# A change to a kernel

A Trainium2 kernel in raw Bass. Each change is traced through the code before it is run; then its result is given, and at the end why.

## The inputs

From the reference program:

~~~python
D_MODEL = 2048
BATCH = 1
SEQ = 256
DEPTH = 2
CHUNK = 64
N_MIXERS = 2
Q_BLOCK = 128
MLA_HEADS = 16
QK_NOPE = 128
QK_ROPE = 64
V_HEAD = 128
Q_LORA = 512
KV_LORA = 512
ROPE_THETA = 10000.0
MLA_QK = QK_NOPE + QK_ROPE
MLA_WIDTH = MLA_HEADS * V_HEAD
MLA_IN = Q_LORA + KV_LORA + QK_ROPE + MLA_WIDTH
ML_HEADS = 8
ML_QK = 128
ML_V = 256
ML_QK_WIDTH = ML_HEADS * ML_QK
ML_WIDTH = ML_HEADS * ML_V
CONV_W = 4
ML_IN = 2 * ML_QK_WIDTH + 2 * ML_WIDTH + 2 * ML_HEADS + ML_WIDTH
ALPHA = (2 * DEPTH) ** 0.25
BETA = (8 * DEPTH) ** -0.25
EPS = 1e-6
N_A_LAYERS = DEPTH // 2
N_B_LAYERS = DEPTH - N_A_LAYERS
HG_KDIM = 128
HG_HEADS = D_MODEL // HG_KDIM
HG_VDIM = D_MODEL // HG_HEADS
HG_FDIM = HG_HEADS * HG_KDIM
HG_BLOCK = CHUNK // 4
FOX_HDIM = 128
FOX_HEADS = D_MODEL // FOX_HDIM
FORGET_BIAS_INIT = 2.0
_drawn_inputs = setup_inputs
def setup_inputs(seed=0):
    out = dict(first_inputs(seed))
    for name, value in second_inputs(seed + 1).items():
        if name != "x":
            out[name + "_2"] = value
    return out
def setup_inputs(seed=0):
    import zlib
    import numpy as np
    out = dict(_drawn_inputs(seed))
    spreads = {}
    factors = {'mla_q_norm': 8.0,
     'mla_kv_norm': 8.0,
     'ml_conv_b': 3.538,
     'ml_head_norm': 8.0,
     'a_out_norm_w_2': 4.509,
     'kv_norm_w_2': 4.888,
     'kv_f_bias_2': 2.694,
     'k_norm_w_2': 8.0,
     'b_norm_w_2': 4.725,
     'b_q_norm_w_2': 8.0,
     'b_out_norm_w_2': 6.076}
    for name, (base, spread) in spreads.items():
        noise = np.random.default_rng([zlib.crc32(name.encode()), seed]).standard_normal(out[name].shape)
        drawn = base * np.exp(spread * noise) if base else spread * noise
        out[name] = __import__('jax').numpy.asarray(drawn.astype(out[name].dtype))
    for name, factor in factors.items():
        out[name] = (out[name] * factor).astype(out[name].dtype)
    return out
~~~

## The kernel

This version passes the check below. Parts that the changes do not touch are left out, as marked.

~~~python
from contextlib import ExitStack
import numpy as np
import concourse.bass as bass
from concourse import mybir
F32 = mybir.dt.float32
F32R = mybir.dt.float32r
I32 = mybir.dt.int32
U8 = mybir.dt.uint8
ALU = mybir.AluOpType
ACT = mybir.ActivationFunctionType
AX = mybir.AxisListType.X
P = 128
T = 256
TB = T // P
D = 2048
KT = D // P
COLS = 512
KU = 2
RAW = 8
SPLIT = 4
NARROW = 64
LAG = 3
EPS = 1e-6
# ... lines 24 to 27 left out
QH = NOPE + ROPE
THETA = 10000.0
# ... lines 30 to 36 stand in the diff
        self.it, self.per = 0, 0
    def mark(self, ins):
        ins.then_inc(self.sem, 1)
        self.n += 1
    def sync(self):
        self.eng.wait_ge(self.sem, self.n + self.it * self.per)
    def then(self, ins):
        self.mark(ins)
        self.sync()
    def enter(self, it, per):
        self.it, self.per, self.start = it, per, self.n
# ... lines 48 to 51 left out
        self.it, self.per = 0, 0
def build(nc, a, out):
    with ExitStack() as ctx:
        sb = lambda name, shape, dt=F32: ctx.enter_context(nc.sbuf_tensor(name, shape, dt))
        sem = lambda name: ctx.enter_context(nc.semaphore(name))
        x_res = sb("x_res", [P, TB, D])
        wraw = sb("wraw", [P, RAW, KU, COLS])
        whi = sb("whi", [P, SPLIT, KU, COLS], F32R)
        wlo = sb("wlo", [P, SPLIT, KU, COLS], F32R)
        TA = (sb("ta_hi", [P, KT, T], F32R), sb("ta_lo", [P, KT, T], F32R))
        TBf = (sb("tb_hi", [P, KT, T], F32R), sb("tb_lo", [P, KT, T], F32R))
        ident = sb("ident", [P, P])
# ... lines 64 to 69 stand in the diff
        nrm = sb("nrm", [P, TB, 4])
        sm = sb("sm", [P, 64])
        eps_col = sm[:, 58:59]
        mask = sb("mask", [P, 384])
        posi = sb("posi", [P, TB], I32)
        lvl = sb("lvl", [P, 7, 64], U8)
        gbias = sb("gbias", [16, 2])
        ARENA = 14080
        arena = sb("arena", [P, ARENA])
        acc = ctx.enter_context(nc.psum_tensor("acc", [P, 2, TB, COLS], F32))
        ps = ctx.enter_context(nc.psum_tensor("ps", [P, 4, COLS], F32))
        ps2 = lambda b: ps[:, b:b + 2, :].rearrange("p a n -> p (a n)")
        class Carve:
# ... lines 83 to 94 left out
        w_loaded = [sem(f"w_loaded{i}") for i in range(RAW)]
        w_high = sem("w_high")
        w_low = sem("w_low")
        w_used = sem("w_used")
        out_b0 = sem("out_b0")
        out_b1 = sem("out_b1")
        x_in = [sem(f"x_in{b}") for b in range(TB)]
        par_in = sem("par_in")
        bias_in = sem("bias_in")
        const_ok = sem("const_ok")
        pool_own, act_own, dve_own = sem("pool_own"), sem("act_own"), sem("dve_own")
        col_pe, col_ok = sem("col_pe"), sem("col_ok")
        rope_arg, rope_ok = sem("rope_arg"), sem("rope_ok")
        tr_src = sem("tr_src")
        half_used = sem("half_used")
        ident_ok = sem("ident_ok")
        tr_pe = sem("tr_pe")
        tr_tmp = sem("tr_tmp")
# ... lines 113 to 119 stand in the diff
                        "a_w_out_2",
                        "kv_w_2", "b_w_in_2", "b_w_out_2")}
        OUT_VIEWS = [Wv[k] for k in ("mla_w_out", "ml_w_out", "a_w_out_2", "b_w_out_2")]
        def first(it):
            return isinstance(it, int) and it == 0
# ... lines 125 to 137 left out
        UNIT, TILE = {}, {}
# ... lines 139 to 158 left out
        phase("l0_out", out_tiles("mla_w_out"), 1)
# ... lines 160 to 164 left out
        phase("l1_out", out_tiles("ml_w_out"), 1)
# ... lines 166 to 174 left out
        def high(act, name, p, it=0):
            tiles = PHD[name][1]
            k, q = places(tiles)[p]
            w, nu, n = tiles[k][4], units(tiles), UNIT[name] + p
# ... lines 179 to 182 left out
        def low(dve, name, p, it=0):
            tiles = PHD[name][1]
            k, q = places(tiles)[p]
            w, nu, n = tiles[k][4], units(tiles), UNIT[name] + p
# ... lines 187 to 189 left out
        def products(pe, name, p, src, it=0, blocks=(0, 1)):
            tiles = PHD[name][1]
            k, q = places(tiles)[p]
            w, kt, nu, n, tt = tiles[k][4], tiles[k][1], units(tiles), UNIT[name] + p, TILE[name] + k
            if q == 0 and tt >= 2:
                for b in blocks:
                    pe.wait_ge((out_b0, out_b1)[b], tt - 1 + len(tiles) * it)
            pe.wait_ge(w_low, n + 1 + nu * it)
            if w <= NARROW:
                for j in range(KU):
                    o = acc[0:w, tt % 2, 0, 0:T]
                    hi, lo, kk = src(k, q + j)
                    wh, wl = whi[:, n % SPLIT, j, 0:w], wlo[:, n % SPLIT, j, 0:w]
                    nc.tensor.matmul(o, wh, hi[:, kk, :], start=q + j == 0, stop=False)
                    nc.tensor.matmul(o, wl, hi[:, kk, :], start=False, stop=False)
                    m = nc.tensor.matmul(o, wh, lo[:, kk, :], start=False, stop=q + j == kt - 1)
                m.then_inc(w_used, 1)
                return
            for j in range(KU):
                for b in blocks:
                    o = acc[:, tt % 2, b, 0:w]
                    hi, lo, kk = src(k, q + j)
                    xh, xl = hi[:, kk, b * P:(b + 1) * P], lo[:, kk, b * P:(b + 1) * P]
                    wh, wl = whi[:, n % SPLIT, j, 0:w], wlo[:, n % SPLIT, j, 0:w]
                    first, end = q + j == 0, q + j == kt - 1
                    nc.tensor.matmul(o, xh, wh, start=first, stop=False)
                    nc.tensor.matmul(o, xh, wl, start=False, stop=False)
                    m = nc.tensor.matmul(o, xl, wh, start=False, stop=end)
            if blocks[-1] == TB - 1:
                m.then_inc(w_used, 1)
            elif end:
                m.then_inc(half_used, 1)
        def first_products(pe, name, src, turned):
            if PHD[name][1][0][4] <= NARROW:
                for p in range(SPLIT):
                    pe.wait_ge(tr_lo, turned - 4 + p // 2 + 1)
                    products(pe, name, p, src)
                return
            for b in range(TB):
                for p in range(SPLIT):
                    if p % 2 == 0:
                        pe.wait_ge(tr_lo, turned - 8 + 4 * b + p // 2 + 1)
                    products(pe, name, p, src, 0, (b,))
        def last_products(pe, name, src):
            nu = length(name)
# ... lines 235 to 240 stand in the diff
        def result(name, k, b, rows):
            w, bank = PHD[name][1][k][4], (TILE[name] + k) % 2
            return acc[0:rows, bank, 0, b * P:(b + 1) * P] if w <= NARROW else acc[:, bank, b, 0:w]
        def evac_act(act, name, k, dst, it=0):
            tile_done(act, name, k, it)
            nc.scalar.activation(dst, result(name, k, 0, dst.shape[0]), ACT.Copy).then_inc(out_b0, 1)
        def evac_dve(dve, name, k, dst, it=0):
# ... lines 248 to 251 left out
        def landed(eng, name, k, it=0):
# ... lines 253 to 255 left out
        def carried(name):
            nu = length(name)
            return {e + LAG - nu: k for k, e in enumerate(ends(name)) if e + LAG >= nu}
        def length(name):
            return units(PHD[name][1])
        def late(name, at):
            return min(at + LAG, length(name) - 1)
        def step(eng, split, evac, name, p, it=0, prev=None):
            split(eng, name, p, it)
# ... lines 265 to 271 stand in the diff
                evac(name, k, it)
        class Turn:
            def __init__(self):
                self.n, self.w = 0, 0
        def turn_pe(pe, cnt, srcs):
            c = cnt.n
            if c >= 4:
                pe.wait_ge(tr_lo, c - 3)
            for j, s in enumerate(srcs):
                m = nc.tensor.transpose(ps[:, c % 4, j * P:(j + 1) * P], s, ident[:])
            m.then_inc(tr_pe, 1)
            cnt.n += 1
        def turn_act(act, cnt, dst, weighted):
            c = cnt.n
            if weighted:
                act.wait_ge(tr_tmp, cnt.w + 1)
                src = tmpT[:, cnt.w % 2, :].rearrange("p (k t) -> p k t", t=P)
                cnt.w += 1
            else:
                act.wait_ge(tr_pe, c + 1)
                src = ps[:, c % 4, :].rearrange("p (k t) -> p k t", t=P)
            nc.scalar.activation(dst, src, ACT.Copy).then_inc(tr_hi, 1)
            cnt.n += 1
        def turn_dve(dve, cnt, dst_hi, dst_lo, col=None):
            c = cnt.n
            bank = ps[:, c % 4, :].rearrange("p (k t) -> p k t", t=P)
            if col is not None:
                dve.wait_ge(tr_pe, c + 1)
                src = tmpT[:, cnt.w % 2, :].rearrange("p (k t) -> p k t", t=P)
                nc.vector.tensor_tensor(src, bank, col.unsqueeze(2).to_broadcast([P, 4, P]),
                                        ALU.mult).then_inc(tr_tmp, 1)
                cnt.w += 1
            else:
                src = bank
# ... lines 306 to 311 stand in the diff
        ez, og0 = [v.rearrange("p (b n) -> p b n", b=TB) for v in (lat[:, 0:1024], lat[:, 1024:2048])]
        krT, cos, sin = A(T), A(TB, 32), A(TB, 32)
# ... lines 314 to 317 left out
        qw = [A(TB, 2 * QH), qw1.rearrange("p (b n) -> p b n", b=TB)]
        kvw = [A(TB, 512) for _ in range(2)]
# ... lines 320 to 326 stand in the diff
        A = Carve()
        A.at = 4 * D
        hn = A(TB, D)
        lnw, lnb = arena[:, 0:D], arena[:, D:2 * D]
        def sems(layer, names):
            return {n: sem(f"l{layer}_{n}") for n in names.split()}
# ... lines 333 to 338 stand in the diff
            def scores(self, pe, g, hh):
                c, w = 4 * g + hh, hh % 2
# ... lines 341 to 348 left out
            def mask_max(self, dve, own, g, hh):
# ... lines 350 to 354 left out
                nc.vector.scalar_tensor_tensor(s, ps[:, w, 0:384], self.scale, self.mask[:], ALU.mult,
                                               ALU.add).then_inc(self.l["msk"], 1)
# ... lines 357 to 411 left out
        def out0_src(k, q):
# ... lines 413 to 451 left out
        def spread(n, nu, first=0):
# ... lines 453 to 459 left out
        A = Carve()
# ... lines 461 to 509 left out
        def out1_src(k, q):
            return TBf[0], TBf[1], q
        A = Carve()
# ... lines 513 to 519 left out
        l2 = sems(2, "tq tf qT nf lf kx kt ge gs dg at df ee op lv sel pv sq ss v rs on og ogp tmp hi lo")
# ... lines 521 to 535 left out
        def group(first, g, n=4):
# ... lines 537 to 541 left out
        A = Carve()
# ... lines 543 to 587 left out
        def _(sp):
            for b in range(TB):
                sp.dma_start(x_res[:, b, :], a["x"][0, b * P:(b + 1) * P, :]).then_inc(x_in[b], 16)
            def load(name, p, it=0):
# ... lines 592 to 594 left out
                nu, n = units(tiles), UNIT[name] + p
# ... lines 596 to 615 left out
        def _(pool):
# ... lines 617 to 621 left out
            pool.dma_start(stage_rows[0:4, 0, :],
                           a["mla_q_norm"].rearrange("o (k p) -> (o k) p", p=P)).then_inc(par_in, 16)
            pool.dma_start(stage_rows[4:8, 0, :],
                           a["mla_kv_norm"].rearrange("o (k p) -> (o k) p", p=P)).then_inc(par_in, 16)
            pool.dma_start(stage_rows[8:72, 0, :],
                           a["ml_conv_w"].rearrange("o w (k p) -> (o w k) p", p=P)).then_inc(par_in, 16)
            pool.dma_start(stage_rows[72:88, 0, :],
                           a["ml_conv_b"].rearrange("o (k p) -> (o k) p", p=P)).then_inc(par_in, 16)
            pool.dma_start(stage_rows[88:104, 0, :],
                           a["ml_head_norm"].rearrange("o (k p) -> (o k) p", p=P)).then_inc(par_in, 16)
            for i, k in enumerate(("a_norm_w_2", "a_out_norm_w_2", "kv_norm_w_2", "b_norm_w_2", "b_out_norm_w_2")):
                v = a[k] if len(a[k].shape) == 2 else a[k].rearrange("(o n) -> o n", o=1)
                pool.dma_start(stage_rows[16 * i:16 * i + 16, 1, :],
# ... lines 635 to 640 stand in the diff
                pool.dma_start(gbias[:, 0:1], a["ml_gate_b"].rearrange("o n -> n o")).then_inc(bias_in, 16)
                pool.dma_start(gbias[:, 1:2], a["kv_f_bias_2"].rearrange("(n o) -> n o", o=1)).then_inc(bias_in, 16)
            own.mark(nc.gpsimd.memset(ones[:], 1.0))
            own.mark(nc.gpsimd.memset(mask[:], 0.0))
            own.then(nc.gpsimd.memset(lvf, 1.0))
# ... lines 646 to 679 left out
        def _(act):
# ... lines 681 to 685 left out
            def first_step(name, dst, weighted):
                turn_x(dst, weighted, 0)
                for p in range(SPLIT):
                    step(act, high, evac, name, p)
                turn_x(dst, weighted, 1)
            def rstd(v, lnv, r):
                own.then(nc.scalar.activation(lnv, v, ACT.Ln))
                return nc.scalar.activation(r, lnv, ACT.Exp, scale=-0.5)
            def evac(name, k, it=0):
# ... lines 695 to 710 stand in the diff
                if p == 12 + LAG:
                    act.wait_ge(rope_arg, 2)
                    nc.scalar.activation(sin.rearrange("p a b -> p (a b)"), angle[:, 4, :], ACT.Sin).then_inc(rope_ok, 1)
                    nc.scalar.activation(cos.rearrange("p a b -> p (a b)"), angle[:, 5, :], ACT.Sin).then_inc(rope_ok, 1)
# ... lines 715 to 728 left out
            def latents3():
                act.wait_ge(l0["kr_pe"], 1)
                nc.scalar.activation(krT, ps[:, 0, 0:T], ACT.Copy).then_inc(l0["kr_T"], 1)
# ... lines 732 to 789 left out
            for s in range(1, 5):
                name = L0_PHASES[s]
                for p in range(length(name)):
                    step(act, high, evac, name, p, 0, (L0_PHASES[s - 1], 0))
                    if s >= 2:
                        l0_side(s - 2, p + length(L0_PHASES[s - 1]), l0_late(s - 2))
# ... lines 796 to 803 stand in the diff
                act.wait_ge(l1["g_row"], 2)
                own.then(nc.scalar.activation(grow[:, 5, :], grow[:, 5, :], ACT.Exp))
                nc.scalar.activation(grow[:, 5, :], grow[:, 5, :], ACT.Ln, bias=1.0).then_inc(l1["g_e"], 1)
            def gates_c():
                act.wait_ge(l1["g_pe2"], 1)
                act.wait_ge(l1["g_col"], 1)
                nc.scalar.activation(emcol, ps[:, 3, 16:32].rearrange("p (b h) -> p b h", b=TB), ACT.Exp,
                                     scale=-1.0).then_inc(l1["g_col"], 1)
            def window_in(s, j):
# ... lines 813 to 817 left out
                nc.scalar.activation(cin[:, :, PAD:], ps2(0).rearrange("p (h t) -> p h t", t=T),
                                     ACT.Copy).then_inc(l1["q_c"], 1)
# ... lines 820 to 889 left out
            for s in range(2):
                for p in range(length("l1_0")):
                    step(act, high, evac, f"l1_{s}", p, 0, (("l1_gates", "l1_0")[s], 0))
                    l1_side(s, p)
            for p in range(length("l1_out")):
                step(act, high, evac, "l1_out", p, 0, ("l1_1", 0))
# ... lines 896 to 908 stand in the diff
                    nc.scalar.activation(qT2.rearrange("p h t -> p (h t)"), ps2(0), ACT.Copy).then_inc(l2["qT"], 1)
                    act.wait_ge(l2["nf"], 1 + g)
                    nc.scalar.activation(dT[:, 0, :], dT[:, 0, :], ACT.Exp).then_inc(l2["lf"], 1)
                    act.wait_ge(l2["lf"], 1 + 2 * g)
                    nc.scalar.activation(dT[:, 0, :], dT[:, 0, :], ACT.Ln, bias=1.0).then_inc(l2["lf"], 1)
                def gate():
# ... lines 915 to 917 left out
                    nc.scalar.activation(e, gw2.rearrange("p b n -> p (b n)"), ACT.Exp, scale=-1.0).then_inc(l2["ge"], 1)
                    act.wait_ge(l2["ge"], 1 + 3 * g)
                    nc.scalar.activation(e, e, ACT.Ln, bias=1.0).then_inc(l2["ge"], 1)
                    act.wait_ge(l2["ge"], 2 + 3 * g)
                    nc.scalar.activation(e, e, ACT.Exp, scale=-1.0).then_inc(l2["ge"], 1)
                def diag():
                    act.wait_ge(l2["kx"], 4 + 4 * g)
                    nc.scalar.activation(kT2.rearrange("p h t -> p (h t)"), dT[:, 0, :], ACT.Exp).then_inc(l2["kt"], 1)
                    decays(0)
                    decays(1)
                def decays(j):
# ... lines 929 to 933 left out
                    for c in (0, 1):
                        nc.scalar.activation(d[:, :, c, :], d[:, :, c, :], ACT.Exp,
                                             scale=(-1.0, 1.0)[c]).then_inc(l2["ee"], 1)
                def norm():
# ... lines 938 to 942 left out
                    nc.scalar.activation(sm[:, 40:48], sm[:, 32:40], ACT.Ln).then_inc(l2["rs"], 1)
                    act.wait_ge(l2["rs"], 1 + 2 * g)
                    nc.scalar.activation(sm[:, 48:56], sm[:, 40:48], ACT.Exp, scale=-0.5).then_inc(l2["rs"], 1)
                def back():
                    for b in range(TB):
                        act.wait_ge(l2["tmp"], b + 1 + TB * g)
                        nc.scalar.activation(heads_of(TBf[0], g, b), tmpT[:, b, :].rearrange("p (k t) -> p k t", t=P),
                                             ACT.Copy).then_inc(l2["hi"], 1)
# ... lines 951 to 960 left out
                    norm()
# ... lines 962 to 967 stand in the diff
                for p in range(length("l2")):
                    step(act, high, evac, "l2", p, it, ("l2", it - 1))
# ... lines 970 to 983 left out
            def forget():
                act.wait_ge(l3["f_row"], 1)
                nc.scalar.activation(frow[:, 1, :], frow[:, 1, :], ACT.Exp).then_inc(l3["f_e"], 1)
# ... lines 987 to 996 left out
            def inverse_root(v, rs, g):
                act.wait_ge(v, g + 1)
                nc.scalar.activation(sm[:, 40:48], sm[:, 32:40], ACT.Ln).then_inc(rs, 1)
                act.wait_ge(rs, 2 * g + 1)
                nc.scalar.activation(sm[:, 48:56], sm[:, 40:48], ACT.Exp, scale=-0.5).then_inc(rs, 1)
            def kv_side(g, p):
# ... lines 1003 to 1006 left out
                def keys():
                    act.wait_ge(l3["kt"], g + 1)
                    act.wait_ge(l3["f_ok"], 2)
                    nc.scalar.activation(kT3[:, group(0, g), :].rearrange("p h t -> p (h t)"), ps2(0), ACT.Copy,
                                         scale=colB[:, 80:81]).then_inc(l3["kT"], 1)
                if p == late("l3_kv", 0):
                    norm()
                if p == late("l3_kv", 5):
                    keys()
            for p in range(6, length("l3_f")):
                step(act, high, evac, "l3_f", p)
# ... lines 1018 to 1024 stand in the diff
                    b, q = n // 4, n % 4
                    turn_act(act, turn, TBf[0][:, 4 * q:4 * q + 4, b * P:(b + 1) * P], True)
            with act.Fori(1, 4) as it:
                for p in range(length("l3_kv")):
                    step(act, high, evac, "l3_kv", p, it, ("l3_kv", it - 1))
                    kv_side(it - 1, p)
            def q_side(g, u):
# ... lines 1032 to 1036 left out
                def turned():
                    act.wait_ge(l3["qt"], g + 1)
                    nc.scalar.activation(qT3.rearrange("p h t -> p (h t)"), ps2(0), ACT.Copy,
                                         scale=sm[:, 56:57]).then_inc(l3["qT"], 1)
# ... lines 1041 to 1104 left out
        def _(dve):
            own = Own(dve, dve_own)
            turn = Turn()
            def constants():
                dve.wait_ge(const_ok, 1)
                dve.wait_ge(bias_in, 48)
# ... lines 1111 to 1117 stand in the diff
                c2 = float(np.float32(np.round((two_pi - c1) * 2 ** 22) / 2 ** 22))
                c3 = float(np.float32(two_pi - c1 - c2))
                for b in range(TB):
                    own.mark(nc.vector.tensor_scalar(angle[:, 0, 32 * b:32 * b + 32], invf, posf[:, b:b + 1], None,
# ... lines 1122 to 1139 left out
            def first_step(name, dst, col=None):
                turn_x(dst, col, 0)
                for p in range(SPLIT):
                    step(dve, low, evac, name, p)
                turn_x(dst, col, 1)
            def last_residual(name, b):
                n = TILE[name] + 3
                if b == 0:
                    dve.wait_ge(half_used, RES[name] + 1)
                else:
                    tile_done(dve, name, 3)
                nc.vector.scalar_tensor_tensor(x_res[:, b, 3 * COLS:], x_res[:, b, 3 * COLS:],
                                               ALPHA if RES[name] < 2 else 1.0, acc[:, n % 2, b, :],
                                               ALU.mult, ALU.add).then_inc((out_b0, out_b1)[b], 1)
            def last_stats(name, b):
                dve.wait_ge((out_b0, out_b1)[b], TILE[name] + 4)
                nc.vector.bn_stats(bstat[:, b, 3, :], x_res[:, b, 3 * COLS:]).then_inc(x_done, 1)
            def residual(name, k):
                al = ALPHA if RES[name] < 2 else 1.0
                c = slice(k * COLS, (k + 1) * COLS)
                for b, done in enumerate((out_b0, out_b1)):
# ... lines 1161 to 1164 left out
                    nc.vector.scalar_tensor_tensor(x_res[:, b, c], x_res[:, b, c], al,
                                                   acc[:, (TILE[name] + k) % 2, b, :],
                                                   ALU.mult, ALU.add).then_inc(done, 1)
                    if RES[name] < 3 and k == 3:
                        dve.wait_ge(done, TILE[name] + k + 1)
                        nc.vector.bn_stats(bstat[:, b, k, :], x_res[:, b, c]).then_inc(x_done, 1)
                if RES[name] < 3 and k < 3:
                    for b, done in enumerate((out_b0, out_b1)):
                        dve.wait_ge(done, TILE[name] + k + 1)
                        nc.vector.bn_stats(bstat[:, b, k, :], x_res[:, b, c]).then_inc(x_done, 1)
            def evac(name, k, it=0):
# ... lines 1176 to 1184 stand in the diff
                evac_dve(dve, name, k, DST(name, k, 1, it, dve), it)
            def statistics(n):
                dve.wait_ge(x_done, 8 * (n + 1))
# ... lines 1188 to 1205 stand in the diff
                if p == 8 + LAG:
                    constants()
            def rotate(dst, x1, x2, n, heads):
# ... lines 1209 to 1214 left out
                nc.vector.tensor_tensor(dst[..., 0:32], t[0], t[1], ALU.subtract).then_inc(*n)
                nc.vector.tensor_tensor(dst[..., 32:64], t[2], t[3], ALU.add).then_inc(*n)
# ... lines 1217 to 1298 left out
            for s in range(1, 5):
                name = L0_PHASES[s]
                for p in range(length(name)):
                    step(dve, low, evac, name, p, 0, (L0_PHASES[s - 1], 0))
# ... lines 1303 to 1312 stand in the diff
                landed(dve, "l1_gates", 0)
                nc.vector.tensor_scalar(gt, gt, gbias[:, 0:1], None, ALU.add).then_inc(l1["g_in"], 1)
# ... lines 1315 to 1441 left out
                    gated_turn(s, 1)
# ... lines 1443 to 1458 stand in the diff
                    f = ps2(2)
# ... lines 1460 to 1462 left out
                    own.mark(nc.vector.tensor_scalar(dT[:, 1, :], f, 0.0, None, ALU.min))
                def decay():
# ... lines 1465 to 1469 left out
                    for h in range(4):
                        nc.vector.tensor_tensor_scan(bT2[:, h, :], ones[:], kT2[:, h, :], 0.0, ALU.mult,
                                                     ALU.add).then_inc(l2["kx"], 1)
# ... lines 1473 to 1490 left out
                def scale(j):
# ... lines 1492 to 1545 left out
                def back():
# ... lines 1547 to 1554 left out
                    for b in range(TB):
                        t = tmpT[:, b, :].rearrange("p (k t) -> p k t", t=P)
                        dve.wait_ge(l2["hi"], b + 1 + TB * g)
                        nc.vector.tensor_tensor(heads_of(TBf[1], g, b), t, heads_of(TBf[0], g, b).bitcast(F32),
                                                ALU.subtract).then_inc(l2["lo"], 1)
# ... lines 1560 to 1571 left out
                    norm()
                if u == L2_AT["back"] + LAG:
# ... lines 1574 to 1579 stand in the diff
                for p in range(length("l2")):
                    step(dve, low, evac, "l2", p, it, ("l2", it - 1))
# ... lines 1582 to 1604 left out
            def stream_scale():
                last_stats("l2_out", 1)
                statistics(2)
                own.then(nc.vector.tensor_tensor(nrm[:, :, 3], mv[:, :, 0], mv[:, :, 0], ALU.mult))
# ... lines 1609 to 1615 stand in the diff
            own.mark(nc.vector.tensor_scalar(sm[:, 56:57], colB[:, 81:82], HD ** -0.5, None, ALU.mult))
            dve.wait_ge(l1["pads"], 2)
            def forget():
# ... lines 1619 to 1626 left out
                nc.vector.tensor_tensor(frow[:, 1, :], frow[:, 1, :], frow[:, 2, :],
                                        ALU.subtract).then_inc(l3["f_ok"], 1)
# ... lines 1629 to 1632 left out
            def head_norm(dst, src, sq, vs, rs, on, g):
                dve.wait_ge(sq, 8 * g + 8)
                nc.vector.tensor_scalar(sm[:, 32:40], sm[:, 32:40], 1.0 / HD, EPS, ALU.mult, ALU.add).then_inc(vs, 1)
# ... lines 1636 to 1732 left out
        def _(pe):
            turn = Turn()
            def turn_block(src, b, q):
                turn_pe(pe, turn, [src[:, b, (4 * q + j) * P:(4 * q + j + 1) * P] for j in range(4)])
            pe.wait_ge(ident_ok, 1)
            for b in range(TB):
                pe.wait_ge(x_in[b], 16)
                for q in range(4):
                    turn_block(x_res, b, q)
            def in_src(k, q):
                return TA[0], TA[1], q
            first_products(pe, "l0_in", in_src, turn.n)
            pe.wait_ge(tr_lo, turn.n)
# ... lines 1746 to 1758 stand in the diff
                m.then_inc(l0["kr_in"], 1)
            def latents():
# ... lines 1761 to 1825 left out
            for p in range(length("l0_0")):
                if p == 16:
                    pe.wait_ge(tr_lo, 12)
# ... lines 1829 to 1839 left out
            for p in range(length("l0_out") - SPLIT):
                if p == 0:
                    pe.wait_ge(tr_lo, 18)
                if p == 12:
# ... lines 1844 to 1857 stand in the diff
                pe.wait_ge(tr_lo, turn.n)
                nc.tensor.matmul(ps[0:8, 2, 0:T], ident[0:16, 0:8], gt, start=True, stop=True)
                nc.tensor.matmul(ps[0:8, 2, T:2 * T], ident[0:16, 8:16], gt, start=True,
# ... lines 1861 to 1868 left out
            def window(s, j):
                landed(pe, f"l1_{s}", j)
                pe.wait_ge(tr_lo, turn.n)
# ... lines 1872 to 1932 left out
            for p in range(length("l1_out") - SPLIT):
                if p == 0:
                    pe.wait_ge(tr_lo, L1_BASE + 6)
                if p == 12:
# ... lines 1937 to 1949 stand in the diff
                    for w, bank in ((qw2, 0), (fw2, 2)):
                        for h in range(4):
                            for b in range(TB):
                                m = nc.tensor.transpose(ps2(bank)[:, h * T + b * P:h * T + (b + 1) * P],
                                                        w[:, b, h * P:(h + 1) * P], ident[:])
# ... lines 1955 to 2004 left out
                    values()
# ... lines 2006 to 2011 stand in the diff
                for p in range(length("l2")):
                    products(pe, "l2", p, in_src, it)
# ... lines 2014 to 2028 left out
            nu = length("l2_out")
# ... lines 2030 to 2147 left out
~~~

## The check

Each version is built for the chip and then run in the instruction-level simulator with its race detector on. The run must end, and the outputs must be finite and agree with the reference within bounds. A version can fail by a data race, a semaphore race, a deadlock, NaN or inf, wrong values, a read of memory that it has not written, or a refusal by the build. The simulator fills memory that was never written with NaN and refuses most reads of bytes that still belong to an earlier tile. The race detector takes semaphore waits and drains, with what follows from them, as order. Queue order serves between TensorE's matmuls and transposes, except in the row-tile case below; on another engine it does not order a compute instruction's write after an earlier compute instruction's read, whatever the distance. It also counts as data races, when nothing orders them, two engines on one PSUM bank and 32-partition quadrant, reads included; two matmuls from different row tiles of one tiling mode into one bank and quadrant; and two Pool instructions in which different Q7 cores both read or both write the same 16 partitions, the cores being counted from each operand's start partition. A wait on an engine's compute instruction covers its earlier compute instructions. Most reads of SBUF or PSUM bytes last written under another tensor's name are refused, padding included.

## Change 1, to the kernel above

~~~diff
--- before.py
+++ after.py
@@ -30,7 +30,7 @@
 H1, MQK, MV, CONV = 8, 128, 256, 4
 H2, HD = 16, 128
 ALPHA = 4 ** 0.25
-NA_ROWS, NB_ROWS = 104, 82
+NA_ROWS, NB_ROWS, NC_ROWS = 104, 82, 64
 class Own:
     def __init__(self, eng, sem):
         self.eng, self.sem, self.n = eng, sem, 0
@@ -64,6 +64,7 @@
         ones = sb("ones", [P, T])
         colA = sb("colA", [P, NA_ROWS])
         colB = sb("colB", [P, NB_ROWS])
+        colC = sb("colC", [P, NC_ROWS])
         tmpT = sb("tmpT", [P, 2, COLS])
         bstat = sb("bstat", [P, TB, 4, 6])
         mv = sb("mv", [P, TB, 2])
@@ -113,7 +114,7 @@
         tr_hi, tr_lo = sem("tr_hi"), sem("tr_lo")
         x_done = sem("x_done")
         lnp_in = sem("lnp_in")
-        nrm_a, nrm_v = sem("nrm_a"), sem("nrm_v")
+        nrm_a, nrm_v, xn_ok = sem("nrm_a"), sem("nrm_v"), sem("xn_ok")
         st_out = sem("st_out")
         Wv = {k: (a[k][0] if len(a[k].shape) == 3 else a[k]).rearrange("(k p) n -> p k n", p=P)
               for k in ("mla_w_in", "mla_w_qb", "mla_w_kvb", "mla_w_out", "ml_w_in", "ml_w_out", "a_w_in_2",
@@ -235,6 +236,7 @@
             for b in range(TB):
                 for p in range(nu - SPLIT, nu):
                     products(pe, name, p, src, 0, (b,))
+        SCALED = {"l2": 6, "l3_kv": 7, "l3_q": 7}
         def tile_done(eng, name, k, it=0):
             tiles = PHD[name][1]
             eng.wait_ge(w_used, UNIT[name] + ends(name)[k] + 1 + units(tiles) * it)
@@ -265,7 +267,7 @@
             if prev and p in carried(prev[0]):
                 evac(prev[0], carried(prev[0])[p], prev[1])
             for k, e in enumerate(ends(name)):
-                if p == e + LAG:
+                if p == (FIRST_L2 if name == "l2" and k == 0 and first(it) else e + LAG):
                     evac(name, k, it)
         def finish(evac, name, it=0):
             for p, k in sorted(carried(name).items()):
@@ -306,6 +308,42 @@
             dve.wait_ge(tr_hi, c + 1)
             nc.vector.tensor_tensor(dst_lo, src, dst_hi.bitcast(F32), ALU.subtract).then_inc(tr_lo, 1)
             cnt.n += 1
+        def ln_cols(n, q, j):
+            k = 4 * q + j
+            return colC[:, 16 * n + k:16 * n + k + 1], colC[:, 32 + 16 * n + k:33 + 16 * n + k]
+        def ta_bank(hl, b, q):
+            return TA[hl][:, 4 * q:4 * q + 4, b * P:(b + 1) * P]
+        def ln_hi(act, own, cnt, n, b, q):
+            c = cnt.n
+            t = tmpT[:, c % 2, :]
+            if q % 2 == 0:
+                act.wait_ge(tr_pe, c + 1)
+                act.wait_ge(tr_lo, c - 1)
+                for j in range(4):
+                    w, s = ln_cols(n, q, j)
+                    own.mark(nc.scalar.activation(t[:, j * P:(j + 1) * P], ps[:, c % 4, j * P:(j + 1) * P],
+                                                  ACT.Identity, bias=s, scale=w))
+                own.sync()
+            else:
+                act.wait_ge(tr_tmp, cnt.w + 1)
+                cnt.w += 1
+            nc.scalar.activation(ta_bank(0, b, q), t.rearrange("p (k t) -> p k t", t=P), ACT.Copy).then_inc(tr_hi, 1)
+            cnt.n += 1
+        def ln_affine(dve, c, n, q):
+            dve.wait_ge(tr_pe, c + 1)
+            t = tmpT[:, c % 2, :]
+            for j in range(4):
+                w, s = ln_cols(n, q, j)
+                m = nc.vector.tensor_scalar(t[:, j * P:(j + 1) * P], ps[:, c % 4, j * P:(j + 1) * P], w, s,
+                                            ALU.mult, ALU.add)
+            m.then_inc(tr_tmp, 1)
+        def ln_lo(dve, cnt, b, q):
+            c = cnt.n
+            dve.wait_ge(tr_hi, c + 1)
+            nc.vector.tensor_tensor(ta_bank(1, b, q), tmpT[:, c % 2, :].rearrange("p (k t) -> p k t", t=P),
+                                    ta_bank(0, b, q).bitcast(F32), ALU.subtract).then_inc(tr_lo, 1)
+            cnt.n += 1
+            cnt.w += q % 2
         A = Carve()
         lat = A(2 * TB * LORA)
         cq = lat.rearrange("p (b n) -> p b n", b=TB)
@@ -320,7 +358,7 @@
         zw = [A(TB, 512) for _ in range(4)]
         early = Carve()
         early.at = A.at - 2048
-        stage_rows, posf, invf, lvf, angle = early(2, P), early(4), early(32), early(7, 64), early(6, TB * 32)
+        stage_rows, posf, invf, lvf, angle = early(3, P), early(4), early(32), early(7, 64), early(6, TB * 32)
         qr, rt = A(TB, 2, ROPE), A(4, TB * 2 * 32)
         qT0, kT0, qrT0 = A(2, T), A(2, T), A(2, T)
         sS, sPT = A(2, 384), A(2, 384)
@@ -333,6 +371,7 @@
         l0 = sems(0,
                   "kr_in lat_sq lat_v lat_r lat_ok kr_ok kr_pe kr_T z_e z_ok rope tr trA trV sc msk mx ex pt ptc pv o")
         SMALL = 24
+        FIRST_L2 = 14
         class Heads:
             def __init__(self, l, scale, mask, qk, v, S, PT):
                 self.l, self.scale, self.mask, self.qk, self.v, self.S, self.PT = l, scale, mask, qk, v, S, PT
@@ -635,6 +674,8 @@
                                v.rearrange("o (k p) -> (o k) p", p=P)).then_inc(par_in, 16)
             pool.dma_start(stage_rows[80:81, 1, :], a["k_norm_w_2"].rearrange("(o n) -> o n", o=1)).then_inc(par_in, 16)
             pool.dma_start(stage_rows[81:82, 1, :], a["b_q_norm_w_2"]).then_inc(par_in, 16)
+            pool.dma_start(stage_rows[0:32, 2, :], a["ln_w"].rearrange("l (k p) -> (l k) p", p=P)).then_inc(par_in, 16)
+            pool.dma_start(stage_rows[32:64, 2, :], a["ln_b"].rearrange("l (k p) -> (l k) p", p=P)).then_inc(par_in, 16)
             with nc.allow_non_contiguous_dma(reason="256 positions"):
                 pool.dma_start(posi[:], a["positions"].rearrange("o (b p) -> p (o b)", p=P)).then_inc(bias_in, 16)
             with nc.allow_non_contiguous_dma(reason="two columns of 16"):
@@ -695,16 +736,17 @@
                 if name in RES:
                     return
                 FREE(act, name, k, it)
-                if name in ("l3_kv", "l3_q"):
+                if name in SCALED:
                     tile_done(act, name, k, it)
-                    act.wait_ge(nrm_a, 5)
+                    act.wait_ge(nrm_a, SCALED[name])
                     nc.scalar.activation(DST(name, k, 0, it, act), result(name, k, 0, P), ACT.Copy,
                                          scale=nrm[:, 0, 2:3]).then_inc(out_b0, 1)
                     return
                 evac_act(act, name, k, DST(name, k, 0, it, act), it)
-            def norm_scalars(n):
-                act.wait_ge(nrm_v, n + 1)
-                rstd(nrm[:, :, 0], nrm[:, :, 1], nrm[:, :, 2]).then_inc(nrm_a, 1)
+            def ln_rstd(n, b):
+                act.wait_ge(nrm_v, 2 * n + b + 1)
+                own.then(nc.scalar.activation(nrm[:, b, 1:2], mv[:, b, 1:2], ACT.Ln, bias=eps_col))
+                nc.scalar.activation(nrm[:, b, 2:3], nrm[:, b, 1:2], ACT.Exp, scale=-0.5).then_inc(nrm_a, 1)
             first_step("l0_in", TA, False)
             for p in range(SPLIT, length("l0_in")):
                 step(act, high, evac, "l0_in", p)
@@ -796,8 +838,18 @@
                     l0_side(s - 1, p, l0_late(s - 1))
                     if name == "l0_out" and p == 22:
                         ln_params(0)
-            norm_scalars(0)
-            first_step("l1_gates", TA, False)
+            ln_rstd(0, 0)
+            ln_hi(act, own, turn, 0, 0, 0)
+            step(act, high, evac, "l1_gates", 0)
+            step(act, high, evac, "l1_gates", 1)
+            ln_hi(act, own, turn, 0, 0, 1)
+            ln_hi(act, own, turn, 0, 0, 2)
+            ln_rstd(0, 1)
+            ln_hi(act, own, turn, 0, 0, 3)
+            step(act, high, evac, "l1_gates", 2)
+            step(act, high, evac, "l1_gates", 3)
+            for q in range(4):
+                ln_hi(act, own, turn, 0, 1, q)
             for p in range(SPLIT, length("l1_gates")):
                 step(act, high, evac, "l1_gates", p)
             def gates_b():
@@ -896,13 +948,23 @@
                 l1_rest(1, p)
                 if p == 22:
                     ln_params(1)
-            norm_scalars(1)
-            for b in range(TB):
+            ln_rstd(1, 0)
+            step(act, high, evac, "l2", 0)
+            ln_hi(act, own, turn, 1, 0, 0)
+            ln_hi(act, own, turn, 1, 0, 1)
+            step(act, high, evac, "l2", 1)
+            ln_hi(act, own, turn, 1, 0, 2)
+            step(act, high, evac, "l2", 2)
+            ln_rstd(1, 1)
+            ln_hi(act, own, turn, 1, 0, 3)
+            step(act, high, evac, "l2", 3)
+            for q in range(4):
+                ln_hi(act, own, turn, 1, 1, q)
+            def stream_scale(b):
                 act.wait_ge(tr_src, 2 + b + 1)
                 own.then(nc.scalar.activation(hn[:, b, :], x_res[:, b, :], ACT.Square, accum_out=nrm[:, b, 3:4]))
                 own.then(nc.scalar.activation(nrm[:, b, 1:2], nrm[:, b, 3:4], ACT.Ln, scale=1.0 / D, bias=eps_col))
                 nc.scalar.activation(nrm[:, b, 2:3], nrm[:, b, 1:2], ACT.Exp, scale=-0.5).then_inc(nrm_a, 1)
-            first_step("l2", TA, True)
             def l2_side(g, u):
                 def turned():
                     act.wait_ge(l2["tq"], 1 + g)
@@ -962,6 +1024,10 @@
                 if u == L2_AT["back"] + LAG:
                     back()
             for p in range(SPLIT, length("l2")):
+                if p == 10:
+                    stream_scale(0)
+                if p == FIRST_L2:
+                    stream_scale(1)
                 step(act, high, evac, "l2", p)
                 l2_side(0, p)
             with act.Fori(1, 4) as it:
@@ -1018,7 +1084,8 @@
             for p in range(length("l3_kv")):
                 step(act, high, evac, "l3_kv", p, 0, ("l3_f", 0))
                 if p == 1:
-                    norm_scalars(2)
+                    act.wait_ge(nrm_v, 5)
+                    rstd(nrm[:, :, 0], nrm[:, :, 1], nrm[:, :, 2]).then_inc(nrm_a, 1)
                 if p == 12:
                     forget()
                 for n in query_banks(p - LAG):
@@ -1111,7 +1178,10 @@
                 dve.wait_ge(col_pe, 1)
                 nc.vector.tensor_copy(colA[:], ps[:, 0, 0:NA_ROWS]).then_inc(col_ok, 1)
                 nc.vector.tensor_copy(colB[:], ps[:, 0, P:P + NB_ROWS]).then_inc(col_ok, 1)
-                dve.wait_ge(col_ok, 2)
+                nc.vector.tensor_copy(colC[:], ps[:, 0, T:T + NC_ROWS]).then_inc(col_ok, 1)
+                dve.wait_ge(col_ok, 3)
+                for c in (colC[:, 16:32], colC[:, 48:64]):
+                    own.mark(nc.vector.tensor_tensor(c, c, colB[:, 0:16], ALU.mult))
                 own.then(nc.vector.tensor_copy(posf[:, 0:TB], posi[:]))
                 two_pi, magic = 2 * np.pi, float(1.5 * 2 ** 23)
                 c1 = 6.28125
@@ -1176,9 +1246,9 @@
                 if name in RES:
                     return residual(name, k)
                 FREE(dve, name, k, it)
-                if name in ("l3_kv", "l3_q"):
+                if name in SCALED:
                     tile_done(dve, name, k, it)
-                    dve.wait_ge(nrm_a, 5)
+                    dve.wait_ge(nrm_a, SCALED[name])
                     nc.vector.tensor_scalar(DST(name, k, 1, it, dve), result(name, k, 1, P), nrm[:, 1, 2:3], None,
                                             ALU.mult).then_inc(out_b1, 1)
                     return
@@ -1188,18 +1258,30 @@
                 for b in range(TB):
                     own.mark(nc.vector.bn_aggr(mv[:, b, :], bstat[:, b, :, :].rearrange("p k s -> p (k s)")))
                 own.sync()
-            def layer_norm(n):
-                statistics(n)
-                nc.vector.tensor_scalar(nrm[:, :, 0], mv[:, :, 1], EPS, None, ALU.add).then_inc(nrm_v, 1)
-                dve.wait_ge(lnp_in, 32 * (n + 1))
-                for b in range(TB):
-                    own.mark(nc.vector.scalar_tensor_tensor(x_res[:, b, :], x_res[:, b, :], mv[:, b, 0:1], lnw,
-                                                            ALU.subtract, ALU.mult))
-                own.sync()
-                dve.wait_ge(nrm_a, n + 1)
-                for b in range(TB):
-                    nc.vector.scalar_tensor_tensor(x_res[:, b, :], x_res[:, b, :], nrm[:, b, 2:3], lnb, ALU.mult,
-                                                   ALU.add).then_inc(tr_src, 1)
+            def ln_stats(n, name, b):
+                last_residual(name, b)
+                last_stats(name, b)
+                dve.wait_ge(x_done, 8 * n + 7 + b)
+                nc.vector.bn_aggr(mv[:, b, :], bstat[:, b, :, :].rearrange("p k s -> p (k s)")).then_inc(nrm_v, 1)
+            def ln_scale(n, b):
+                dve.wait_ge(nrm_a, 2 * n + b + 1)
+                for c in (slice(0, COLS), slice(COLS, D)):
+                    nc.vector.tensor_scalar(x_res[:, b, c], x_res[:, b, c], mv[:, b, 0:1], nrm[:, b, 2:3],
+                                            ALU.subtract, ALU.mult).then_inc(xn_ok, 1)
+            def ln_stream(n, i):
+                if i == 0:
+                    dve.wait_ge(lnp_in, 32 * (n + 1))
+                    dve.wait_ge(xn_ok, 4 * n + 4)
+                piece = lambda j: (j // 4, slice(j % 4 * COLS, (j % 4 + 1) * COLS))
+                if i > 0:
+                    own.sync()
+                    b, c = piece(i - 1)
+                    m = nc.vector.tensor_tensor(x_res[:, b, c], x_res[:, b, c], lnb[:, c], ALU.add)
+                    if i % 4 == 0:
+                        m.then_inc(tr_src, 1)
+                if i < 8:
+                    b, c = piece(i)
+                    own.mark(nc.vector.tensor_tensor(x_res[:, b, c], x_res[:, b, c], lnw[:, c], ALU.mult))
             first_step("l0_in", TA)
             for p in range(SPLIT, length("l0_in")):
                 step(dve, low, evac, "l0_in", p)
@@ -1303,10 +1385,27 @@
                     if s >= 2:
                         l0_side(s - 2, p + length(L0_PHASES[s - 1]), l0_late(s - 2))
                     l0_side(s - 1, p, l0_late(s - 1))
-            finish(evac, "l0_out")
-            layer_norm(0)
-            dve.wait_ge(tr_src, 2)
-            first_step("l1_gates", TA)
+            at = turn.n
+            ln_stats(0, "l0_out", 0)
+            ln_scale(0, 0)
+            step(dve, low, evac, "l1_gates", 0)
+            step(dve, low, evac, "l1_gates", 1)
+            ln_affine(dve, at + 1, 0, 1)
+            ln_lo(dve, turn, 0, 0)
+            ln_lo(dve, turn, 0, 1)
+            ln_stats(0, "l0_out", 1)
+            ln_lo(dve, turn, 0, 2)
+            ln_affine(dve, at + 3, 0, 3)
+            ln_scale(0, 1)
+            ln_lo(dve, turn, 0, 3)
+            step(dve, low, evac, "l1_gates", 2)
+            step(dve, low, evac, "l1_gates", 3)
+            ln_affine(dve, at + 5, 0, 1)
+            ln_lo(dve, turn, 1, 0)
+            ln_lo(dve, turn, 1, 1)
+            ln_affine(dve, at + 7, 0, 3)
+            ln_lo(dve, turn, 1, 2)
+            ln_lo(dve, turn, 1, 3)
             for p in range(SPLIT, length("l1_gates")):
                 step(dve, low, evac, "l1_gates", p)
             def gates_a():
@@ -1443,16 +1542,33 @@
             for s in range(2):
                 for p in range(length("l1_0")):
                     step(dve, low, evac, f"l1_{s}", p, 0, (("l1_gates", "l1_0")[s], 0))
+                    if s == 0 and p < 9:
+                        ln_stream(0, p)
                     l1_side(s, p)
             for p in range(length("l1_out")):
                 step(dve, low, evac, "l1_out", p, 0, ("l1_1", 0))
                 l1_rest(1, p)
-            finish(evac, "l1_out")
-            layer_norm(1)
-            for b in range(TB):
-                dve.wait_ge(nrm_a, 3 + b)
-                nc.vector.tensor_scalar(hn[:, b, :], x_res[:, b, :], nrm[:, b, 2:3], None, ALU.mult).then_inc(tr_src, 1)
-            first_step("l2", TA, colB[:, 0:16])
+            at = turn.n
+            ln_stats(1, "l1_out", 0)
+            ln_scale(1, 0)
+            step(dve, low, evac, "l2", 0)
+            ln_affine(dve, at + 1, 1, 1)
+            ln_lo(dve, turn, 0, 0)
+            ln_lo(dve, turn, 0, 1)
+            step(dve, low, evac, "l2", 1)
+            ln_stats(1, "l1_out", 1)
+            ln_lo(dve, turn, 0, 2)
+            ln_affine(dve, at + 3, 1, 3)
+            ln_scale(1, 1)
+            step(dve, low, evac, "l2", 2)
+            ln_lo(dve, turn, 0, 3)
+            step(dve, low, evac, "l2", 3)
+            ln_affine(dve, at + 5, 1, 1)
+            ln_lo(dve, turn, 1, 0)
+            ln_lo(dve, turn, 1, 1)
+            ln_affine(dve, at + 7, 1, 3)
+            ln_lo(dve, turn, 1, 2)
+            ln_lo(dve, turn, 1, 3)
             def l2_side(g, u):
                 flat = lambda v: v.rearrange("p h t -> p (h t)")
                 def turned():
@@ -1574,6 +1690,8 @@
                     back()
             for p in range(SPLIT, length("l2")):
                 step(dve, low, evac, "l2", p)
+                if p - SPLIT < 9:
+                    ln_stream(1, p - SPLIT)
                 l2_side(0, p)
             with dve.Fori(1, 4) as it:
                 own.enter(it, L2_OWN)
@@ -1609,7 +1727,7 @@
                 nc.vector.scalar_tensor_tensor(nrm[:, :, 0], mv[:, :, 1], EPS, nrm[:, :, 3], ALU.add,
                                                ALU.add).then_inc(nrm_v, 1)
             def scale_diagonals():
-                dve.wait_ge(nrm_a, 5)
+                dve.wait_ge(nrm_a, 7)
                 for b in range(TB):
                     nc.vector.tensor_scalar(rdiag[:, b * P:(b + 1) * P], ident[:], nrm[:, b, 2:3], None,
                                             ALU.mult).then_inc(l3["r_dg"], 1)
@@ -1746,13 +1864,15 @@
             for p in range(SPLIT, length("l0_in")):
                 products(pe, "l0_in", p, in_src)
                 if p == 8:
-                    pe.wait_ge(par_in, 16 * 12)
+                    pe.wait_ge(par_in, 16 * 14)
+                    nc.tensor.transpose(ps[:, 0, T:T + NC_ROWS], stage_rows[0:NC_ROWS, 2, :],
+                                        ident[0:NC_ROWS, 0:NC_ROWS])
                     nc.tensor.transpose(ps[:, 0, 0:NA_ROWS], stage_rows[0:NA_ROWS, 0, :], ident[0:NA_ROWS, 0:NA_ROWS])
                     nc.tensor.transpose(ps[:, 0, P:P + NB_ROWS], stage_rows[0:NB_ROWS, 1, :],
                                         ident[0:NB_ROWS, 0:NB_ROWS]).then_inc(col_pe, 1)
             def key_part():
                 landed(pe, "l0_in", 2)
-                pe.wait_ge(col_ok, 2)
+                pe.wait_ge(col_ok, 3)
                 for b in range(TB):
                     m = nc.tensor.transpose(ps[:, 0, b * ROPE:(b + 1) * ROPE], krf[:, b * P:(b + 1) * P],
                                             ident[0:ROPE, 0:ROPE])
@@ -1844,14 +1964,25 @@
                     pe.wait_ge(tr_lo, 20)
                 products(pe, "l0_out", p, out0_src)
                 l0_side(3, p, l0_at("l0_out"))
-            last_products(pe, "l0_out", out0_src)
-            for b in range(TB):
-                pe.wait_ge(tr_src, b + 1)
-                for q in range(4):
-                    turn_block(x_res, b, q)
-            first_products(pe, "l1_gates", in_src, turn.n)
-            pe.wait_ge(tr_lo, turn.n)
-            for p in range(SPLIT, length("l1_gates")):
+            def ln_turn(n, b, q):
+                pe.wait_ge(xn_ok, 4 * n + 2 * b + (1 if q == 0 else 2))
+                turn_block(x_res, b, q)
+            def ln_last_products(name, src, n):
+                nu = length(name)
+                for p in range(nu - SPLIT, nu):
+                    products(pe, name, p, src, 0, (0,))
+                for i in range(SPLIT):
+                    products(pe, name, nu - SPLIT + i, src, 0, (1,))
+                    if i > 0:
+                        ln_turn(n, 0, i - 1)
+            at = turn.n
+            ln_last_products("l0_out", out0_src, 0)
+            ln_turn(0, 0, 3)
+            for q in range(4):
+                ln_turn(0, 1, q)
+            for p in range(length("l1_gates")):
+                if p % 2 == 0:
+                    pe.wait_ge(tr_lo, at + 4 + p // 2 + 1)
                 products(pe, "l1_gates", p, in_src)
             def gates_a():
                 pe.wait_ge(l1["g_in"], 1)
@@ -1937,13 +2068,25 @@
                     pe.wait_ge(tr_lo, L1_BASE + 8)
                 products(pe, "l1_out", p, out1_src)
                 l1_rest(1, p)
-            last_products(pe, "l1_out", out1_src)
-            for b in range(TB):
-                pe.wait_ge(tr_src, 4 + b + 1)
-                for q in range(4):
-                    turn_block(hn, b, q)
-            first_products(pe, "l2", in_src, turn.n)
-            pe.wait_ge(tr_lo, turn.n)
+            at = turn.n
+            ln_last_products("l1_out", out1_src, 1)
+            pe.wait_ge(tr_lo, at + 1)
+            products(pe, "l2", 0, in_src, 0, (0,))
+            ln_turn(1, 0, 3)
+            products(pe, "l2", 1, in_src, 0, (0,))
+            pe.wait_ge(tr_lo, at + 2)
+            products(pe, "l2", 2, in_src, 0, (0,))
+            ln_turn(1, 1, 0)
+            products(pe, "l2", 3, in_src, 0, (0,))
+            ln_turn(1, 1, 1)
+            pe.wait_ge(tr_lo, at + 5)
+            products(pe, "l2", 0, in_src, 0, (1,))
+            products(pe, "l2", 1, in_src, 0, (1,))
+            ln_turn(1, 1, 2)
+            pe.wait_ge(tr_lo, at + 6)
+            products(pe, "l2", 2, in_src, 0, (1,))
+            ln_turn(1, 1, 3)
+            products(pe, "l2", 3, in_src, 0, (1,))
             def l2_side(g, u):
                 def turned():
                     landed(pe, "l2", 1, g)
@@ -2006,6 +2149,8 @@
                 if u == L2_AT["back"]:
                     back()
             for p in range(SPLIT, length("l2")):
+                if p in (4, 6):
+                    pe.wait_ge(tr_lo, at + 7 + (p - 4) // 2)
                 products(pe, "l2", p, in_src)
                 l2_side(0, p)
             with pe.Fori(1, 4) as it:
~~~

### Trace

1. Hunks in order, no judgement.
- `NC_ROWS = 64`, new `colC` [128, 64], new semaphore `xn_ok`.
- `SCALED = {"l2": 6, "l3_kv": 7, "l3_q": 7}`; `step` evacuates tile 0 of l2 at `FIRST_L2` = 14 on the first pass.
- Helpers `ln_cols`, `ta_bank`, `ln_hi`, `ln_affine`, `ln_lo`: `tmpT` slot `c % 2`, `ps` bank `c % 4`, `tr_pe`, `tr_tmp`, `tr_hi`, `tr_lo`.
- `stage_rows` grows to 3 rows of P; two more DMAs on `par_in`.
- ACT: `evac` through SCALED, `ln_rstd`, new l1_gates and l2 openings, `stream_scale(b)`, `nrm_v` wait of 5.
- DVE: `colC` copy and scaling, `ln_stats`, `ln_scale`, `ln_stream`, new openings, `nrm_a` wait of 7.
- PE: `par_in` 16*14, a third transpose into bank 0, `col_ok` 3, `ln_turn`, `ln_last_products`, new product order.

2. Staging. `par_in` had 5 + 5 + 2 = 12 DMAs; two more give 14, as waited. `early` takes 384 + 4 + 32 + 448 + 384 = 1252 words, inside the 2048 words it overlays. In bank 0 the transposes take columns 0:104, 128:210 and 256:320, so they are disjoint and fit 512. Rows 0:64 of `stage_rows[:, 2]` are filled by the two DMAs (32 + 32). `colC` is copied, `col_ok` reaches 3, and both scalings by `colB[:, 0:16]` follow that wait. `own.then` on `posf` covers their marks. Closed.

3. Column indices. Norm n uses weight 16n+k and bias 32+16n+k. Layer 1 uses 16:32 and 48:64, exactly the ranges multiplied by `a_norm_w_2`. The RMS factor moves to the l2 evacuation, a per-row scale of a linear product. Values agree.

4. Scalar counts. `ln_stats` raises `nrm_v` to 1, 2, 3, 4 and the later statistics to 5. `ln_rstd` raises `nrm_a` to 4, `stream_scale` to 6, the last `rstd` to 7. These match 2n+b+1, 6, 7 and 5. Could ACT rewrite `nrm[:, b, 2:3]` while DVE still reads it? `ln_rstd(1, b)` waits on a `nrm_v` increment issued after `ln_scale(0, b)`, and `stream_scale(b)` waits on `tr_src`, issued after `ln_scale(1, b)`. Closed.

5. Does delaying l2 tile 0 lock anything? DVE runs `ln_stream(1, p - 4)`: i = 4 at p = 8 gives `tr_src` 3, i = 8 at p = 12 gives 4. ACT needs 3 at p = 10 and 4 at p = 14. PE needs tile 0 evacuated at p = 16, after step 14. No cycle is visible there.

6. `xn_ok`: two increments per block and norm. `ln_turn(0, 0, 0)` waits 1, q = 1..3 wait 2; block 1 waits 3 and 4. The first piece covers columns 0:512 (q = 0), the second the rest. `ln_stream(0, 0)` waits 4, and its DVE step also follows completed transposes through `tr_pe`. Closed.

7. ACT's writes of `tmpT`. For an even turn `act.wait_ge(tr_lo, c - 1)` means turns through c-2 are finished. `ln_lo(c-2)` itself waited for `tr_hi`, so both old readers of the slot are done. Closed by that line.

8. DVE's writes of `tmpT` in odd turns. `ln_affine` has one wait, `dve.wait_ge(tr_pe, c + 1)`, then writes `t = tmpT[:, c % 2, :]`. The previous user of that slot is turn c-2, whose `ln_lo` reads it on the same DVE queue. Which wait orders that read before the write? Let turns be counted from `at` for l1_gates.
- Turn 3 after `ln_lo` of turn 1: `ln_stats(0, "l0_out", 1)` lies between. Its `last_stats` waits on the `out_b1` increment of a DVE instruction later than that `ln_lo`, and that wait covers it. Ordered.
- Turn 7 after `ln_lo` of turn 5: the DVE lines are `ln_lo(dve, turn, 1, 1)` and immediately `ln_affine(dve, at + 7, 0, 3)`. The only wait between is `tr_pe` ≥ at+8.

9. What does `tr_pe` = at+8 carry? PE issues turn 7 after `pe.wait_ge(tr_lo, c - 3)`, which is at+4: turns 0 to 3. `xn_ok` ≥ 4 comes from `ln_scale(0, 1)`, issued before `ln_lo` of turn 3. The l1_gates products, which wait for larger `tr_lo`, come after all eight transposes. So PE has not seen `tr_lo` = at+6, the increment of turn 5's `ln_lo`. ACT's even turn 6 waits only at+5, and DVE does not wait on ACT between the two lines anyway.

10. Are the bytes the same? at+5 and at+7 have equal parity, so both use one slot. `ln_lo` reads all 512 columns; each `ln_affine` instruction writes 128 of them. The race check does not accept queue order on the Vector engine for a write after an earlier read. The Trainium skill's Vector engine page describes a pipeline DRAIN but warns that it is a start-to-start gap, not a visibility fence; it gives nothing to order these two for the detector. The suspicion stands as an unordered write after read.

11. Turn 5 after turn 3 in l1: between them stand `step` 2 and 3. PE's turn 5 carries `tr_lo` ≥ at+2 only and no `w_low` of l1_gates. The body of `low` is left out, so this pair is not decided by it; turn 7 does not need it.

12. The old `turn_dve` was different: its wait on `tr_hi` of the intermediate turn depended on a later `tr_tmp` increment, which covered the earlier `ln_lo`. The new order puts no such wait between `ln_lo` of turn 5 and `ln_affine` of turn 7.

13. The l2 opening. Turn 5's transposes follow `products(pe, "l2", 3, ...)`, which waits on `w_low` from `low` 3, issued after `ln_lo` of turn 3. Turn 7 follows `pe.wait_ge(tr_lo, at + 6)`, which includes turn 5. Both pairs are ordered there, so the missing edge is confined to l1_gates.

14. Remaining: turn totals stay 8 per norm on all three engines. `cnt.w` and `tr_tmp` gain 4 and 4 instead of 0 and 8, equal on ACT and DVE. Later users of `tr_src` are left out and decide nothing here.

15. Weighing: values, counts and progress look right on the printed lines. The one firm fault is the `tmpT` write of turn 7 in l1_gates against turn 5's read, with no wait between them on any schedule. The expected outcome is a data race report.

Verdict before the run: it fails with a data race (chance of passing: 12 in 100).

### Result

The version was refused by the build.

~~~text
AssertionError: ran out of SBUF while allocating tensor arena (dt.float32[128, 14080]); need 56320B, have 56184B (base=173160, top=229344)
  line 2290, in kernel: build(nc, args, out)
  line 79, in build: arena = sb("arena", [P, ARENA])
  line 55, in <lambda>: sb = lambda name, shape, dt=F32: ctx.enter_context(nc.sbuf_tensor(name, shape, dt))
~~~

## Trying a fix

The build needs 56320 bytes per partition for `arena` (14080 fp32 words) and has 56184, so 136 are missing. The change added `colC`, 64 fp32 columns or 256 bytes, before it; without that line 56440 bytes would have remained, enough for `arena`. The larger `stage_rows` lies inside `arena` and costs nothing here. A repair must free 136 bytes without cutting a live carve; the layer-0 carve likely fills `ARENA`, so that stays. `ones` spends 1024 bytes on one constant: a stored strip of 8 columns, read through a step-0 view of shape [P, T], frees 992. Its memset must address the stored strip. The race of steps 8 to 10 stands behind this refusal, so `ln_affine` also waits for the previous reader of its `tmpT` slot.

~~~diff
--- before.py
+++ after.py
@@ -62,5 +62,6 @@
         TBf = (sb("tb_hi", [P, KT, T], F32R), sb("tb_lo", [P, KT, T], F32R))
         ident = sb("ident", [P, P])
-        ones = sb("ones", [P, T])
+        ones_col = sb("ones", [P, 8])
+        ones = ones_col[:, 0:1].to_broadcast([P, T])
         colA = sb("colA", [P, NA_ROWS])
         colB = sb("colB", [P, NB_ROWS])
@@ -331,4 +332,5 @@
             cnt.n += 1
         def ln_affine(dve, c, n, q):
+            dve.wait_ge(tr_lo, c - 1)
             dve.wait_ge(tr_pe, c + 1)
             t = tmpT[:, c % 2, :]
@@ -682,5 +684,5 @@
                 pool.dma_start(gbias[:, 0:1], a["ml_gate_b"].rearrange("o n -> n o")).then_inc(bias_in, 16)
                 pool.dma_start(gbias[:, 1:2], a["kv_f_bias_2"].rearrange("(n o) -> n o", o=1)).then_inc(bias_in, 16)
-            own.mark(nc.gpsimd.memset(ones[:], 1.0))
+            own.mark(nc.gpsimd.memset(ones_col[:], 1.0))
             own.mark(nc.gpsimd.memset(mask[:], 0.0))
             own.then(nc.gpsimd.memset(lvf, 1.0))
~~~

With 992 bytes returned, 57176 stand against 56320, so `arena` fits. Reads of `ones` keep shape and values; a left-out use that refuses a step of 0 is the main risk of the patch. `tr_lo` of c - 1 is reached by `turn_dve` and `ln_lo` calls issued earlier on the same engine, so it adds no deadlock. Left-out arena users may still race with the later `ln_stream` reads of `lnw` and `lnb`, which lowers the odds. Chance of passing: 60 in 100.

The patched version was refused by the build.

~~~text
AssertionError: TensorCopy output 0 (ones): the access pattern [[8, 16], [0, 256]] ([step, count] pairs, steps in elements) names some elements more than once. No semaphore wait can go between two writes of one instruction, and bass does not define which of them stays (an accumulating DMA loses additions). Name each element once, or split the instruction into several, each waiting for the one before to complete.
  line 2292, in kernel: build(nc, args, out)
  line 1173, in build: @block.vector
  line 1774, in _: forget()
  line 1752, in forget: nc.vector.tensor_copy(negF, frow[:, 3, :]).then_inc(l3["f_ok"], 1)
~~~

### A second try, on top of the first

The first try's patch fell short: `arena` was allocated, but left-out code writes `negF`, 16 partitions by 256 elements, into the tensor `ones`, so a step-0 view cannot be its output. `ones` must be a full tile again, and 136 bytes must come from elsewhere. The two norms never need their columns together. A 32-column `colC` saves 128 bytes: norm 0 is copied at the start, norm 1 is loaded by DMA after norm 0's last reader and multiplied by `colB[:, 0:16]` before `ln_stats(1, "l1_out", 0)`. ACT's waits on `tr_tmp` and its own marks cover the old readers; `nrm_v` covers the new columns. The last 8 bytes are `posi`, moved behind `angle` in the early carve. The wait in `ln_affine` stays.

~~~diff
--- before.py
+++ after.py
@@ -62,9 +62,8 @@
         TBf = (sb("tb_hi", [P, KT, T], F32R), sb("tb_lo", [P, KT, T], F32R))
         ident = sb("ident", [P, P])
-        ones_col = sb("ones", [P, 8])
-        ones = ones_col[:, 0:1].to_broadcast([P, T])
+        ones = sb("ones", [P, T])
         colA = sb("colA", [P, NA_ROWS])
         colB = sb("colB", [P, NB_ROWS])
-        colC = sb("colC", [P, NC_ROWS])
+        colC = sb("colC", [P, NC_ROWS // 2])
         tmpT = sb("tmpT", [P, 2, COLS])
         bstat = sb("bstat", [P, TB, 4, 6])
@@ -74,5 +73,4 @@
         eps_col = sm[:, 58:59]
         mask = sb("mask", [P, 384])
-        posi = sb("posi", [P, TB], I32)
         lvl = sb("lvl", [P, 7, 64], U8)
         gbias = sb("gbias", [16, 2])
@@ -117,4 +115,5 @@
         lnp_in = sem("lnp_in")
         nrm_a, nrm_v, xn_ok = sem("nrm_a"), sem("nrm_v"), sem("xn_ok")
+        lnc_in = sem("lnc_in")
         st_out = sem("st_out")
         Wv = {k: (a[k][0] if len(a[k].shape) == 3 else a[k]).rearrange("(k p) n -> p k n", p=P)
@@ -312,5 +311,5 @@
         def ln_cols(n, q, j):
             k = 4 * q + j
-            return colC[:, 16 * n + k:16 * n + k + 1], colC[:, 32 + 16 * n + k:33 + 16 * n + k]
+            return colC[:, k:k + 1], colC[:, 16 + k:17 + k]
         def ta_bank(hl, b, q):
             return TA[hl][:, 4 * q:4 * q + 4, b * P:(b + 1) * P]
@@ -362,4 +361,5 @@
         early.at = A.at - 2048
         stage_rows, posf, invf, lvf, angle = early(3, P), early(4), early(32), early(7, 64), early(6, TB * 32)
+        posi = early(TB).bitcast(I32)
         qr, rt = A(TB, 2, ROPE), A(4, TB * 2 * 32)
         qT0, kT0, qrT0 = A(2, T), A(2, T), A(2, T)
@@ -684,5 +684,5 @@
                 pool.dma_start(gbias[:, 0:1], a["ml_gate_b"].rearrange("o n -> n o")).then_inc(bias_in, 16)
                 pool.dma_start(gbias[:, 1:2], a["kv_f_bias_2"].rearrange("(n o) -> n o", o=1)).then_inc(bias_in, 16)
-            own.mark(nc.gpsimd.memset(ones_col[:], 1.0))
+            own.mark(nc.gpsimd.memset(ones[:], 1.0))
             own.mark(nc.gpsimd.memset(mask[:], 0.0))
             own.then(nc.gpsimd.memset(lvf, 1.0))
@@ -951,4 +951,7 @@
                 if p == 22:
                     ln_params(1)
+                    with nc.allow_non_contiguous_dma(reason="two sets of 16 columns"):
+                        for c, key in ((colC[:, 0:16], "ln_w"), (colC[:, 16:32], "ln_b")):
+                            act.dma_start(c, a[key][1:2, :].rearrange("o (k p) -> p (o k)", p=P)).then_inc(lnc_in, 16)
             ln_rstd(1, 0)
             step(act, high, evac, "l2", 0)
@@ -1181,8 +1184,7 @@
                 nc.vector.tensor_copy(colA[:], ps[:, 0, 0:NA_ROWS]).then_inc(col_ok, 1)
                 nc.vector.tensor_copy(colB[:], ps[:, 0, P:P + NB_ROWS]).then_inc(col_ok, 1)
-                nc.vector.tensor_copy(colC[:], ps[:, 0, T:T + NC_ROWS]).then_inc(col_ok, 1)
+                rows = ps[:, 0, T:T + NC_ROWS].rearrange("p (a l k) -> p a l k", a=2, l=2)
+                nc.vector.tensor_copy(colC[:].rearrange("p (a k) -> p a k", a=2), rows[:, :, 0, :]).then_inc(col_ok, 1)
                 dve.wait_ge(col_ok, 3)
-                for c in (colC[:, 16:32], colC[:, 48:64]):
-                    own.mark(nc.vector.tensor_tensor(c, c, colB[:, 0:16], ALU.mult))
                 own.then(nc.vector.tensor_copy(posf[:, 0:TB], posi[:]))
                 two_pi, magic = 2 * np.pi, float(1.5 * 2 ** 23)
@@ -1552,4 +1554,8 @@
                 l1_rest(1, p)
             at = turn.n
+            dve.wait_ge(lnc_in, 32)
+            for c in (colC[:, 0:16], colC[:, 16:32]):
+                nc.vector.tensor_tensor(c, c, colB[:, 0:16], ALU.mult).then_inc(col_ok, 1)
+            dve.wait_ge(col_ok, 5)
             ln_stats(1, "l1_out", 0)
             ln_scale(1, 0)
~~~

Against 56184 bytes, 128 from `colC` and 8 from `posi` give 56320 by the printed shapes, what `arena` needs; this has no slack. `lnc_in` reaches 32 with two DMAs, and `col_ok` 5 follows on DVE, so no cycle arises. The `tmpT` race is closed by the wait on `tr_lo`. Remaining risks are the strided load, left-out uses of `posi`, and left-out arena users against `ln_stream`. Chance of passing: 57 in 100.

The patched version passed the check.

The run confirms that the 56320 bytes of `arena` now fit and that the values hold; the patched version was not run on a chip. The patch cures both faults for the check, though none of its hunks was tested alone. It no longer keeps norm 1's columns from the start, though their rows are still staged and transposed, and by the printed shapes it leaves no slack. "`ones` spends 1024 bytes on one constant" is false: `negF` is written there too. That layer 0 "likely fills `ARENA`" was a guess at left-out lines. Nor does the message show that `ones` "must be a full tile again": another place for `negF` was not tried.

## Why change 1 failed

An SBUF tensor must fit between the allocator's base and top when its turn comes; the rule comes from the message. Counted from the printed base and top, 120 bytes were spare before the change; `colC` takes 256, so by the message `arena` is 136 short. By the Trainium skill's SBUF page, 224 KiB less 16 KiB of DMA-descriptor scratch, the printed shapes would leave 88 bytes. The allocator has 224 fewer, 192 in the base and 32 at the top, likely padding or a reserve.

On a chip. The build refuses this version, so no program exists and nothing reaches a chip.

The trace in hindsight. Step 2 went wrong by what it left out. It fitted `stage_rows` into the arena's overlay and then traced how `colC` is filled, but never added `colC` to the tensors allocated outside the arena. Space was assumed. A margin of 88 bytes by the page's budget had to be named as the first risk, because a refusal precedes any simulated race.

Steps 8 to 10 named a second fault, turn 7's `tmpT` write after turn 5's read in l1_gates. No run of the failing version shows it, but the reasoning holds on the printed lines. The patched version lacks it: with c = at+7 the added wait needs at+6, which includes the increment of turn 5's `ln_lo`.

Step 12 compared with the wrong case. The old `first_step("l1_gates", TA)` passed no `col`, so `turn_dve` read the PSUM bank and did not write `tmpT` there. Its argument fits the old l2 opening, which passed `colB[:, 0:16]`.

Step 15 called the race the one firm fault and expected its report. The SBUF shortage was a fault too, and it stopped the build before any race check.

To carry over. When a change adds or widens a permanent SBUF tensor, sum every allocation in bytes per partition against the usable size before tracing order. Against the page's budget, treat a remainder below the allocator's own overhead, 224 bytes here, as a likely refusal. Counted from the allocator's printed base and top, a sum that leaves no slack by the printed shapes can still be enough, as the last patch shows.
